# A change to a kernel

A Trainium2 kernel in Tile for eight cores. Each change is traced through the code before it is run; then its result is given, and at the end why.

## The inputs

From the reference program:

~~~python
D_MODEL = 1024
BATCH = 1
SEQ = 512
DEPTH = 1
CHUNK = 64
HG_HEADS = 4
HG_DK = 128
HG_DV = 128
HG_KWIDTH = HG_HEADS * HG_DK
HG_VWIDTH = HG_HEADS * HG_DV
GDN_HEADS = 4
GDN_DK = 128
GDN_DV = 128
GDN_QK = GDN_HEADS * GDN_DK
GDN_V = GDN_HEADS * GDN_DV
CONV_K = 4
PEER_HEADS = 8
PEER_DKEY = 256
PEER_NKEYS = 128
PEER_TOPK = 16
PEER_EXPERTS = PEER_NKEYS * PEER_NKEYS
PEER_BLOCK = 128
EPS = 1e-6
IN_SIZES = (HG_KWIDTH, HG_KWIDTH, HG_VWIDTH, HG_VWIDTH, 2 * GDN_QK + GDN_V, GDN_V, GDN_HEADS, GDN_HEADS, D_MODEL, D_MODEL)
IN_COLS = sum(IN_SIZES)
kernel_name = "hybrid_hgrn2_gdn_peer_adaln"
_drawn_inputs = setup_float32
def setup_float32(seed: int = 0) -> dict:
    key = jax.random.key(0)
    ks = jax.random.split(key, 24)
    f32 = jnp.float32
    nrm = lambda k, shp, s: (jax.random.normal(k, shp, f32) * s)
    dt = jnp.exp(jax.random.uniform(ks[10], (DEPTH, GDN_HEADS), f32, minval=math.log(1e-3), maxval=math.log(1e-1)))
    return {
        'x': nrm(ks[0], (BATCH, SEQ, D_MODEL), 1.0),
        'c': nrm(ks[1], (BATCH, D_MODEL), 1.0),
        'ada_w': nrm(ks[2], (DEPTH, D_MODEL, 6 * D_MODEL), 0.5 * D_MODEL ** -0.5),
        'ada_b': nrm(ks[3], (DEPTH, 6 * D_MODEL), 0.01),
        'norm1_g': 1.0 + nrm(ks[4], (DEPTH, D_MODEL), 0.02),
        'norm2_g': 1.0 + nrm(ks[5], (DEPTH, D_MODEL), 0.02),
        'final_g': 1.0 + nrm(ks[6], (D_MODEL,), 0.02),
        'w_in': nrm(ks[7], (DEPTH, D_MODEL, IN_COLS), D_MODEL ** -0.5),
        'hg_lb_logits': nrm(ks[8], (DEPTH, HG_KWIDTH), 0.5),
        'hg_norm_g': 1.0 + nrm(ks[9], (DEPTH, HG_DV), 0.02),
        'gdn_conv_w': nrm(ks[11], (DEPTH, CONV_K, 2 * GDN_QK + GDN_V), CONV_K ** -0.5),
        'gdn_a_log': jnp.log(jax.random.uniform(ks[12], (DEPTH, GDN_HEADS), f32, minval=1.0, maxval=16.0)),
        'gdn_dt_bias': dt + jnp.log(-jnp.expm1(-dt)),
        'gdn_norm_g': 1.0 + nrm(ks[13], (DEPTH, GDN_DV), 0.02),
        'w_branch_hg': nrm(ks[14], (DEPTH, HG_VWIDTH, D_MODEL), HG_VWIDTH ** -0.5),
        'w_branch_gdn': nrm(ks[15], (DEPTH, GDN_V, D_MODEL), GDN_V ** -0.5),
        'w_out': nrm(ks[16], (DEPTH, D_MODEL, D_MODEL), D_MODEL ** -0.5),
        'peer_wq': nrm(ks[17], (DEPTH, D_MODEL, PEER_HEADS * PEER_DKEY), D_MODEL ** -0.5),
        'peer_subkeys': nrm(ks[18], (DEPTH, PEER_HEADS, 2, PEER_NKEYS, PEER_DKEY // 2), (PEER_DKEY // 2) ** -0.5),
        'peer_u': nrm(ks[19], (DEPTH, PEER_EXPERTS, D_MODEL), D_MODEL ** -0.5),
        'peer_v': nrm(ks[20], (DEPTH, PEER_EXPERTS, D_MODEL), PEER_HEADS ** -0.5),
    }
def setup_float32(seed=0):
    import zlib
    import numpy as np
    out = dict(_drawn_inputs(seed))
    spreads = {}
    factors = {'ada_b': 5.902,
     'norm1_g': 8.0,
     'norm2_g': 53.84,
     'final_g': 7.588,
     'hg_norm_g': 26.225,
     'gdn_a_log': 3.219,
     'gdn_norm_g': 32.762}
    for name, (base, spread) in spreads.items():
        noise = np.random.default_rng([zlib.crc32(name.encode()), seed]).standard_normal(out[name].shape)
        drawn = base * np.exp(spread * noise) if base else spread * noise
        out[name] = __import__('jax').numpy.asarray(drawn.astype(out[name].dtype))
    for name, factor in factors.items():
        out[name] = (out[name] * factor).astype(out[name].dtype)
    return out
def setup_inputs():
    return {k: jnp.asarray(v).astype(jnp.bfloat16) for k, v in setup_float32(0).items()}
~~~

## The kernel

This version passes the check below. Parts that the changes do not touch are left out, as marked.

~~~python
from concourse import mybir
import concourse.bass as bass
import numpy as np
F16 = mybir.dt.float16
F32 = mybir.dt.float32
BF = mybir.dt.bfloat16
I32 = mybir.dt.int32
A = mybir.AluOpType
AF = mybir.ActivationFunctionType
AX = mybir.AxisListType.X
G8 = [list(range(8))]
W8 = ("core_a", "core_b", "hbm")
EPS = 1e-6
def input_shard_spec():
    return {
        "ada_w": (None, W8, None),
        "c": (None, W8),
        "peer_wq": (None, None, W8),
        "peer_subkeys": (None, W8, None, None, None),
        "peer_u": (None, W8, None),
        "peer_v": (None, W8, None),
        "gdn_a_log": (None, ("core_a", "core_b")),
        "gdn_dt_bias": (None, ("core_a", "core_b")),
    }
# ... lines 25 to 43 left out
def kernel(tc, ins, outs):
    nc = tc.nc
    gp = nc.gpsimd
    class Ordered:
        def __init__(self, eng):
            self.eng = eng
        def __getattr__(self, name):
            f = getattr(self.eng, name)
            def call(*a, **k):
                r = f(*a, **k)
                if r is not None and hasattr(r, "ins"):
                    tc.keep_in_program_order(r)
                return r
            return call
    v, sc, pe, sy = Ordered(nc.vector), Ordered(nc.scalar), Ordered(nc.tensor), Ordered(nc.sync)
    ident_np, pack_np, dyn_np = _const_tables()
    identD = nc.inline_tensor(ident_np)
    packD = nc.inline_tensor(pack_np)
    dynD = nc.inline_tensor(dyn_np)
    w_in = ins["w_in"]
    def coll(out, inn, **kw):
        with tc.collective(replica_groups=G8, shared_outs=[out], sems=1) as cc:
            inc = cc.remote_dma_broadcast_einops(out, inn, remote_sem=cc.sems[0], **kw)
            cc.wait_inc(cc.sems[0], inc, acquire=[out])
    def mm(out, lhsT, rhs, start=True, stop=True):
        pe.matmul(out, lhsT=lhsT, rhs=rhs, start=start, stop=stop)
    def tt(e, out, a, b, op=A.mult):
        e.tensor_tensor(out=out, in0=a, in1=b, op=op)
    with tc.sbuf_pool(name="per", bufs=1) as per:
        ppc = tc.tile_pool(name="ps", bufs=5, space=bass.MemoryType.PSUM)
        pp = ppc.__enter__()
        plc = tc.tile_pool(name="lg", bufs=3, space=bass.MemoryType.PSUM)
        plp = plc.__enter__()
        def ps(name, shape=(128, 512), dt=F32):
            return pp.tile(list(shape), dt, name=name, tag="ps")
        def pslong(name, shape=(128, 512), dt=F32):
            return plp.tile(list(shape), dt, name=name, tag="lg")
# ... lines 81 to 83 left out
        slot = (nc.tensor.partition_id() // 2) * 2
        ident = per.tile([128, 128], F16, name="ident")
        identb = per.tile([128, 128], BF, name="identb")
        identf = per.tile([128, 64], F32, name="identf")
        pack = per.tile([128, 128 + 128 + 192 + 7 * 128], F16, name="pack")
        dyn = per.tile([128, 8], F32, name="dyn")
# ... lines 90 to 93 left out
        onesb = per.tile([128, 128], BF, name="onesb")
        mh = per.tile([128, 4], F32, name="mh")
        cA = per.tile([128, 68], F32, name="cA")
        cB = per.tile([128, 18], F32, name="cB")
        mods = per.tile([128, 48], F32, name="mods")
        a2 = per.tile([128, 8], F32, name="a2")
        UT = per.tile([128, 8, 2048], BF, name="UT")
        wq = per.tile([128, 8, 256], BF, name="wq")
        skT = per.tile([128, 2, 128], BF, name="skT")
        x1T = per.tile([128, 8, 64], F32, name="x1T")
        h2T = per.tile([128, 2, 8, 32], F16, name="h2T")
        H2 = per.tile([128, 2, 8, 8, 32], F16, name="H2")
        v.memset(onesb[:], 1.0)
        ph = per.tile([128, 2], F32, name="ph")
        def rstd(pool, name, p, n, scale, eps, parts=128):
            t = pool.tile([parts, n], F32, name=name + "s")
            v.tensor_scalar(out=t[:], in0=p, scalar1=scale, scalar2=eps, op0=A.mult, op1=A.add)
            r = pool.tile([parts, n], F32, name=name + "r")
            tt(gp, r[:], t[:], mh[0:parts, 0:n], A.pow)
            return r
# ... lines 114 to 117 left out
        ada = pa.tile([128, 6144], BF, name="ada")
        cc_t = pa.tile([128, 1], BF, name="cc_t")
        vecA = pa.tile([68, 128], BF, name="vecA")
        vecB = pa.tile([18, 128], BF, name="vecB")
        xt = pa.tile([128, 2, 1024], BF, name="xt")
        xh = pa.tile([3, 1024], BF, name="xh")
        xo = pa2.tile([64, 1024], BF, name="xo")
        Wh = pa.tile([128, 8, 8, 128], BF, name="Wh")
        Wab = pa.tile([128, 8, 8], BF, name="Wab")
        Wg = pa.tile([128, 8, 512], BF, name="Wg")
        Wbh = pa2.tile([128, 4, 1024], BF, name="Wbh")
        Wbg = pa2.tile([128, 4, 1024], BF, name="Wbg")
        Wo = pa2.tile([128, 8, 1024], BF, name="Wo")
        sk = pa2.tile([128, 2, 128], BF, name="sk")
        alog = pa.tile([128, 2], BF, name="alog")
        def wload(j):
            sy.dma_start(out=Wh[:, :, j, :], in_=w_in[0, :, bass.ds(h * 128 + 512 * j, 128)].rearrange("(k p) c -> p k c", p=128))
        dum = pa.tile([128, 512], BF, name="dum")
        gp.memset(dum[:], 0.0)
        gp.memset(mh[:], -0.5)
        gp.memset(ph[:], 0.5)
        attT = pa.tile([128, 2, 128], F16, name="attT")
        def warm_pe(n, lhsT=None, rhs=None):
            pd = pslong("pdum")
            l = dum[:, 0:128] if lhsT is None else lhsT
            r = dum[:] if rhs is None else rhs
            for _ in range(n):
                mm(pd[0:l.shape[-1], 0:r.shape[-1]], l, r)
        sc.dma_start(out=cc_t[:], in_=ins["c"][:, :].rearrange("o p -> p o"))
        sc.dma_start(out=ident[:], in_=identD[:, :])
        sy.dma_start(out=xh[:], in_=ins["x"][0, bass.ds(half * 253, 3), :])
        sy.dma_start(out=ada[:, 0:2048], in_=ins["ada_w"][0, :, 0:2048])
        for t in range(2):
            sy.dma_start(out=xt[:, t, :], in_=ins["x"][0, bass.ds(half * 256 + 128 * t, 128), :])
        gp.dma_start(out=vecA[0:48, :], in_=ins["ada_b"][0, :].rearrange("(r p) -> r p", p=128))
        gp.dma_start(out=vecA[48:56, :], in_=ins["norm1_g"][0, :].rearrange("(r p) -> r p", p=128))
        sy.dma_start(out=vecA[56:68, :], in_=ins["gdn_conv_w"][0].rearrange("t (j c) -> j t c", j=3)[:, :, bass.ds(h * 128, 128)])
        wload(5)
        gp.dma_start(out=alog[:, 0:1], in_=ins["gdn_a_log"][:, :].to_broadcast([128, 1]))
        gp.dma_start(out=alog[:, 1:2], in_=ins["gdn_dt_bias"][:, :].to_broadcast([128, 1]))
        gp.memset(attT[:], 0.0)
        warm_pe(8)
        cf = pa.tile([128, 1], F32, name="cf")
        silc = pa.tile([128, 1], F16, name="silc")
# ... lines 162 to 165 left out
        ssx = pa.tile([128, 2], F32, name="ssx")
        ssh = pa.tile([3, 1], F32, name="ssh")
        sqd = pa.tile([128, 1024], BF, name="sqd")
        sqd2 = pa.tile([128, 1024], BF, name="sqd2")
        sc.activation(out=sqd[0:3, :], in_=xh[:], func=AF.Square, accum_out=ssh[:])
        rsh = rstd(pa, "rsh", ssh[:], 1, 1.0 / 1024, EPS, parts=3)
        mp = pa.tile([128, 16], F32, name="mp")
# ... lines 173 to 176 left out
        mr0 = pa.tile([128, 8, 16], F32, name="mr0")
        coll(mr0[:], mp[:], repeat="R p f -> S p R f")
        v.tensor_copy(Wh[0:1, 0, 4, 0:1], mp[0:1, 0:1])
        wload(4)
        sy.dma_start(out=Wab[:], in_=w_in[0, :, 4096:4104].rearrange("(k p) c -> p k c", p=128))
        sy.dma_start(out=dyn[:], in_=dynD[:, bass.ds(pid * 8, 8)])
        wload(1)
        sy.dma_start(out=pack[:], in_=packD[:, :])
        wload(0)
        wload(6)
        wload(2)
        sy.dma_start(out=ada[:, 2048:6144], in_=ins["ada_w"][0, :, 2048:6144])
        wload(3)
        wload(7)
        sy.dma_start(out=Wg[:], in_=w_in[0, :, bass.ds(h * 512 + 4104, 512)].rearrange("(k p) c -> p k c", p=128))
        sy.dma_start(out=vecB[0:8, :], in_=ins["norm2_g"][0, :].rearrange("(r p) -> r p", p=128))
        sy.dma_start(out=vecB[8:16, :], in_=ins["final_g"][:].rearrange("(r p) -> r p", p=128))
        sy.dma_start(out=vecB[16:17, :], in_=ins["hg_norm_g"][:, :])
        sy.dma_start(out=vecB[17:18, :], in_=ins["gdn_norm_g"][:, :])
        sy.dma_start(out=xo[0:32, :], in_=ins["x"][0, bass.ds(pid * 32, 32), :])
        sy.dma_start(out=xo[32:64, :], in_=ins["x"][0, bass.ds(pid * 32 + 256, 32), :])
        sy.dma_start(out=sk[:], in_=ins["peer_subkeys"][0, 0].rearrange("z n d -> n z d"))
        NT0 = 2
        for q in range(NT0):
            sy.dma_start_transpose(out=UT[:, :, q * 256:(q + 1) * 256], in_=ins["peer_u"][0, q * 256:(q + 1) * 256, :])
        sy.dma_start(out=Wbh[:], in_=ins["w_branch_hg"][0].rearrange("(k p) c -> p k c", p=128))
        sy.dma_start(out=Wbg[:], in_=ins["w_branch_gdn"][0].rearrange("(k p) c -> p k c", p=128))
        pv = ps("pv", (128, 1024), BF)
        pe.transpose(pv[:, 0:68], vecA[:], identb[0:68, 0:68])
# ... lines 206 to 209 left out
        ea = pa.tile([128, 1], F32, name="ea")
        sc.activation(out=ea[:], in_=alog[:, 0:1], func=AF.Exp)
        spd = pa.tile([128, 1], F32, name="spd")
        sc.activation(out=spd[:], in_=ea[:], func=AF.Softplus)
        xn = pa.tile([128, 2, 1024], F16, name="xn")
        xnh = pa.tile([3, 1024], F16, name="xnh")
        v.tensor_scalar(out=xnh[:], in0=xh[:], scalar1=rsh[:], scalar2=None, op0=A.mult)
        dg = pa.tile([128, 12, 128], F16, name="dg")
# ... lines 218 to 235 left out
        a1 = pa.tile([128, 8], F32, name="a1")
        v.scalar_tensor_tensor(out=a1[:], in0=mods[:, 8:16], scalar=1.0, in1=cA[:, 48:56], op0=A.add, op1=A.mult)
        hT = pa.tile([128, 8, 259], F16, name="hT")
        hh = pa.tile([128, 8, 3], F32, name="hh")
# ... lines 240 to 242 left out
        Wab2 = pa.tile([128, 8, 2], F16, name="Wab2")
        Wab3 = pa.tile([128, 8, 2], F32, name="Wab3")
        wtmp = pa.tile([128, 8, 8], F32, name="wtmp")
# ... lines 246 to 258 left out
        tri32 = pa.tile([128, 128], F32, name="tri32")
        gp.tensor_copy(tri32[:], tri16)
        dtb = pa.tile([128, 1], F32, name="dtb")
        gp.tensor_copy(dtb[:], alog[:, 1:2])
        def proj(j, lo, name, p=None, ks=range(8)):
            p = ps(name) if p is None else p
            for k in ks:
                mm(p[:, 0:259 - lo], Wh[:, k, j, :], hT[:, k, lo:259], k == 0, k == 7)
            return p
        ext = pa.tile([128, 3, 259], F16, name="ext")
        tg = pa.tile([128, 3, 256], F16, name="tg")
        kq = pa.tile([128, 2, 256], F16, name="kq")
        vs = pa.tile([128, 256], F16, name="vs")
        sq = pa.tile([128, 2, 256], BF, name="sq")
        ab = pa.tile([128, 2, 2], F32, name="ab")
        pms = pslong("pms")
        pb = pms[:, 16:272]
        F_ = pa.tile([128, 256], F16, name="F_")
        Kt = pa.tile([128, 256], F16, name="Kt")
        Qt = pa.tile([128, 256], F16, name="Qt")
        th = pa.tile([128, 256], F32, name="th")
        tq = pa.tile([128, 256], F16, name="tq")
        def conv_mm(i, j):
            p = ps("cv%d" % i)
            for tap in range(4):
                mm(p[:, 0:256], dg[:, 4 * (j - 4) + tap, :], ext[:, i, tap:tap + 256], tap == 0, tap == 3)
            return p
        def conv_post(i, p):
            sc.activation(out=tg[:, i, :], in_=p[:, 0:256], func=AF.Tanh, scale=0.5)
            o = vs[:] if i == 2 else kq[:, i, :]
            v.scalar_tensor_tensor(out=o, in0=tg[:, i, :], scalar=1.0, in1=p[:, 0:256], op0=A.add, op1=A.mult)
            if i < 2:
                tt(v, sq[:, i, :], o, o)
        def conv_dots(i):
            for t in range(2):
                ts = slice(128 * t, 128 * t + 128)
                mm(pkk[:, 256 * i + 128 * t:256 * i + 128 * t + 128], kq[:, 0, ts], kq[:, i, ts])
            for t in range(2):
                ts = slice(128 * t, 128 * t + 128)
                mm(pms[:, 4 + 2 * i + t:5 + 2 * i + t], sq[:, i, ts], onesb[:, 0:1])
        for t in range(2):
            for k in range(8):
                mm(pms[:, 2 * t:2 * t + 2], hT[:, k, 3 + 128 * t:131 + 128 * t], Wab2[:, k, :], k == 0, k == 7)
        v.tensor_copy(ab[:], pms[:, 0:4].rearrange("p (t c) -> p t c", t=2))
        p5 = proj(5, 0, "pj5")
        spl = pa.tile([128, 2], F32, name="spl")
        sc.activation(out=spl[:], in_=ab[:, :, 1], func=AF.Softplus, bias=dtb[:, 0:1])
        bt = pa.tile([128, 2, 2], F32, name="bt")
        sc.activation(out=bt[:, 1, :], in_=ab[:, :, 0], func=AF.Tanh, scale=0.5)
        beta = bt[:, 0, :]
        ld = pa.tile([128, 2], F32, name="ld")
# ... lines 310 to 312 left out
        ldb = pa.tile([128, 2, 128], F32, name="ldb")
# ... lines 314 to 316 left out
        for t in range(2):
            mm(pb[:, 128 * t:128 * t + 128], ldb[:, t, :], tri32[:])
        mm(pms[:, 8:10], tri32[:], ld[:])
        v.tensor_scalar(out=beta, in0=bt[:, 1, :], scalar1=0.5, scalar2=0.5, op0=A.mult, op1=A.add)
        pkk = pslong("pkk")
        conv_post(0, pc0)
        conv_dots(0)
        bc = pa.tile([128, 2], F32, name="bc")
        v.tensor_copy(bc[:], pms[:, 8:10])
        dec = pa.tile([128, 2, 128], F32, name="dec")
        for t in range(2):
            v.tensor_scalar(out=dec[:, t, :], in0=pb[:, 128 * t:128 * t + 128], scalar1=bc[:, t:t + 1], scalar2=0.0, op0=A.subtract, op1=A.min)
        decT = pa.tile([128, 2, 128], F16, name="decT")
# ... lines 330 to 333 left out
        sk2 = pa.tile([128, 3, 2], F32, name="sk2")
        v.tensor_scalar(out=sk2[:, 0, :], in0=pms[:, 4:6], scalar1=4 * EPS, scalar2=None, op0=A.add)
        v.reciprocal(sk2[:, 1, :], sk2[:, 0, :])
        gk = pa.tile([128, 2, 2], F32, name="gk")
# ... lines 338 to 340 left out
        BT = pa.tile([128, 2, 128], F16, name="BT")
        for t in range(2):
            v.scalar_tensor_tensor(out=BT[:, t, :], in0=pkk[:, 128 * t:128 * t + 128], scalar=g[:, t:t + 1], in1=decT[:, t, :], op0=A.mult, op1=A.mult)
        NB = pa.tile([128, 7, 2, 128], F16, name="NB")
        def mkNB(l, e):
            tt(e, NB[:, l], BT[:], lmask[:, l].unsqueeze(1).to_broadcast([128, 2, 128]))
        mkNB(0, v)
        idb = ident[:].unsqueeze(1).to_broadcast([128, 2, 128])
        Tm = pa.tile([128, 2, 128], F16, name="Tm0")
        TT = pa.tile([128, 2, 128], F16, name="TT0")
# ... lines 351 to 360 left out
        def f_pq():
            proj(0, 3, "", pq, range(4, 8))
            sc.activation(out=tq[:], in_=pq[:, 0:256], func=AF.Tanh, scale=0.5)
            v.scalar_tensor_tensor(out=Qt[:], in0=tq[:], scalar=1.0, in1=pq[:, 0:256], op0=A.add, op1=A.mult)
        def f_p6a():
            box["p6"] = proj(6, 0, "pj6", None, range(4))
        def f_p6b():
            proj(6, 0, "", box["p6"], range(4, 8))
            sc.copy(ext[:, 2, :], box["p6"][:, 0:259])
        def f_hg0():
            hg_small(0)
            tt(v, Qt[:], Qt[:], F_[:])
        v.tensor_scalar(out=ngk, in0=g, scalar1=-1.0, scalar2=None, op0=A.mult)
        sqk = pa.tile([128, 2], F32, name="sqk")
        v.tensor_scalar(out=sk2[:, 2, :], in0=sk2[:, 0, :], scalar1=0.25, scalar2=None, op0=A.mult)
        tt(gp, sqk[:], sk2[:, 2, :], ph[:], A.pow)
        eq = pa.tile([128, 2], F32, name="eq")
        ebT = pa.tile([128, 2, 128], F16, name="ebT")
        e3 = pa.tile([128, 3, 2], F32, name="e3")
        e3i = pa.tile([128, 3, 2], F32, name="e3i")
# ... lines 381 to 384 left out
        aqk = pa.tile([128, 2, 128], F16, name="aqk")
        Vhg = pa.tile([128, 2, 128], F16, name="Vhg")
        Keb = pa.tile([128, 2, 128], F16, name="Keb")
        kd = pa.tile([128, 2, 128], F16, name="kd")
        Vg = pa.tile([128, 2, 128], F16, name="Vg")
        qe = pa.tile([128, 2, 128], F16, name="qe")
        gS = pa.tile([128, 8, 4, 32], F16, name="gS")
        gR = pa2.tile([128, 8, 4, 32], F16, name="gR")
        sgn = pa.tile([128, 2, 256], F32, name="sgn")
        tgo = pa.tile([128, 2, 256], F16, name="tgo")
        Gf = pa.tile([128, 2], F32, name="Gf")
        K7 = pa.tile([128, 2, 128], F16, name="K7")
        S1l = pa.tile([128, 2, 128], F16, name="S1l")
        st = pa.tile([128, 160], F32, name="st")
        stv = st[:, 0:128].bitcast(F16).rearrange("p (a b) -> p a b", a=2)
        def gate(c, ks=range(8)):
            if ks[0] == 0:
                box["gt%d" % c] = ps("pgt%d" % c)
            p = box["gt%d" % c]
            for k in ks:
                mm(p[:, 0:256], Wg[:, k, 128 * c:128 * c + 128], hT[:, k, 3:259], k == 0, k == 7)
            if ks[-1] == 7:
                sc.activation(out=gS[:, :, c, :], in_=p[:, 0:256].rearrange("p (s t) -> p s t", s=8), func=AF.Tanh, scale=0.5)
        box = {}
        def hg_small(li):
            for t in range(2):
                for b in range(4):
                    cs = slice(128 * t + 32 * b, 128 * t + 32 * b + 32)
                    mm(box["pl"][32 * b:32 * b + 32, li, 32 * t:32 * t + 32], Kt[:, cs], Qt[:, cs])
        Gp = F_
        def hg_level(l):
# ... lines 416 to 425 left out
            else:
                for t in range(2):
                    c0 = 128 * t
                    mm(plb[0:64, t, 64:128], Kt[:, c0:c0 + 64], Qt[:, c0 + 64:c0 + 128])
            n = 256 // (2 * m)
            Gv = Gp[:].rearrange("p (n b) -> p n b", b=2)
            Kv = Kt[:].rearrange("p (n b m) -> p n b m", b=2, m=m)
            Qv = Qt[:].rearrange("p (n b m) -> p n b m", b=2, m=m)
            Gn = pa.tile([128, n], F16, name="G%d" % l)
            tt(v, Kv[:, :, 0, :], Kv[:, :, 0, :], Gv[:, :, 1:2].to_broadcast([128, n, m]))
            tt(v, Qv[:, :, 1, :], Qv[:, :, 1, :], Gv[:, :, 0:1].to_broadcast([128, n, m]))
            tt(v, Gn[:], Gv[:, :, 0], Gv[:, :, 1])
            Gp = Gn
        def f_conv1():
            box["c1"] = conv_mm(1, 4)
            return lambda: conv_post(1, box["c1"])
        def f_conv2():
            box["c2"] = conv_mm(2, 6)
            return lambda: conv_post(2, box["c2"])
        def f_ptk():
            p = box["ptk"] = ps("ptk", (128, 2, 128), F16)
            for t in range(2):
                pe.transpose(p[:, t, :], kq[:, 0, 128 * t:128 * t + 128], ident[:])
            sc.activation(out=e3[:], in_=e3i[:], func=AF.Exp)
            def post():
                for t in range(2):
                    v.tensor_scalar(out=Keb[:, t, :], in0=p[:, t, :], scalar1=e3[:, 0, t:t + 1], scalar2=None, op0=A.mult)
                    v.tensor_scalar(out=kd[:, t, :], in0=p[:, t, :], scalar1=e3[:, 2, t:t + 1], scalar2=None, op0=A.mult)
            return post
        def f_qdots():
            conv_dots(1)
            sc.activation(out=ebT[:], in_=pb.rearrange("p (a b) -> p a b", a=2), func=AF.Exp)
            def post():
                v.tensor_scalar(out=eq[:], in0=pms[:, 6:8], scalar1=EPS / 128, scalar2=4 * EPS * EPS / 128, op0=A.mult, op1=A.add)
                v.scalar_tensor_tensor(out=aqk[:], in0=pkk[:, 256:512].rearrange("p (a b) -> p a b", a=2), scalar=1.0 / 128, in1=decT[:], op0=A.mult, op1=A.mult)
                v.scalar_tensor_tensor(out=qe[:], in0=kq[:, 1, :].rearrange("p (a b) -> p a b", a=2), scalar=1.0 / 128, in1=ebT[:], op0=A.mult, op1=A.mult)
            return post
        def f_pvv(t):
            if t == 0:
                box["pvv"] = ps("pvv")
            p = box["pvv"]
            for k in range(8):
                mm(p[:, 128 * t:128 * t + 128], hT[:, k, 3 + 128 * t:131 + 128 * t], Wh[:, k, 2, :], k == 0, k == 7)
            if t == 0:
                return None
            return lambda: sc.copy(Vhg[:], p[:, 0:256].rearrange("p (a b) -> p a b", a=2))
        def f_ptv():
            p = ps("ptv", (128, 2, 128), F16)
            for t in range(2):
                pe.transpose(p[:, t, :], vs[:, 128 * t:128 * t + 128], ident[:])
            def post():
                for t in range(2):
                    sc.activation(out=Vg[:, t, :], in_=p[:, t, :], func=AF.Copy, scale=sqk[:, t:t + 1])
            return post
        def f_pm2():
            p = ps("pm2")
            for j in range(32):
                mm(p[:, j:j + 1], ada[:, 2048 + 128 * j:2176 + 128 * j], silc[:])
            return lambda: v.tensor_copy(st[:, 128:160], p[:, 0:32])
        def f_og(i, j, ks):
            if ks[0] == 0:
                box["og%d" % i] = ps("pg%d" % j)
            p = proj(j, 3, "", box["og%d" % i], ks)
            if ks[-1] < 7:
                return None
            def post():
                sc.activation(out=tgo[:, i, :], in_=p[:, 0:256], func=AF.Tanh, scale=0.5)
                v.scalar_tensor_tensor(out=sgn[:, i, :], in0=tgo[:, i, :], scalar=1.0, in1=p[:, 0:256], op0=A.add, op1=A.mult)
            return post
        def f_k7():
            v.tensor_copy(Gf[:], Gp[:])
            p = ps("pk7", (128, 2, 128), F16)
            for t in range(2):
                pe.transpose(p[:, t, :], Kt[:, 128 * t:128 * t + 128], ident[:])
            return lambda: sc.copy(K7[:], p[:])
        X2 = pa.tile([128, 2, 2, 128], F16, name="X2")
        att6 = pa.tile([128, 6, 64], F32, name="att6")
        att32 = pa.tile([128, 64], F16, name="att32")
        def f_att1():
            pl = box["pl"]
            tt(v, att6[:].rearrange("p l (a b) -> p l a b", a=2), pl[:, 0:6, :].rearrange("p l (a b) -> p l a b", a=2),
               hmask.unsqueeze(2).to_broadcast([128, 6, 2, 32]))
        def f_att2():
            plb = box["plb"]
            with nc.allow_low_precision("one non-zero term per sum"):
                v.tensor_reduce(out=att32[:], in_=att6[:].rearrange("p l f -> p f l"), axis=AX, op=A.add)
            for b in range(2):
                v.tensor_copy(attT[64 * b:64 * b + 32, :, 64 * b + 32:64 * b + 64], plb[64 * b:64 * b + 32, :, 64 * b + 32:64 * b + 64])
            v.tensor_copy(attT[0:64, :, 64:128], plb[0:64, :, 64:128])
        def f_att3():
            for b in range(4):
                v.tensor_copy(attT[32 * b:32 * b + 32, :, 32 * b:32 * b + 32], att32[32 * b:32 * b + 32, :].rearrange("p (a b) -> p a b", a=2))
            v.tensor_scalar(out=X2[:, 0, 0, :], in0=Qt[:, 0:128], scalar1=flag, scalar2=None, op0=A.mult)
            v.tensor_scalar(out=X2[:, 0, 1, :], in0=Qt[:, 128:256], scalar1=flag, scalar2=Gf[:, 0:1], op0=A.mult, op1=A.mult)
        def f_pS():
            p = ps("pS", (128, 2, 128))
            for t in range(2):
                mm(p[:, t, :], K7[:, t, :], Vhg[:, t, :])
            def post():
                sc.copy(S1l[:], p[:])
                v.scalar_tensor_tensor(out=stv[:, 0, :], in0=S1l[:, 0, :], scalar=Gf[:, 1:2], in1=p[:, 1, :], op0=A.mult, op1=A.add)
            return post
        def inv_level(l, Tm, TT, f1, f2):
            pz = ps("pz%d" % l, (128, 4, 128))
            if 2 <= l + 1 <= 6:
                mkNB(l + 1, v)
            for t in range(2):
                mm(pz[:, t, :], NB[:, l, t, :], Tm[:, t, :], True, False)
                mm(pz[:, t, :], ident[:], ident[:], False, True)
            Z = pa.tile([128, 2, 128], F16, name="Z%d" % l, tag="Z%d" % (l % 2))
            sc.copy(Z[:], pz[:, 0:2, :])
            f1()
            TT2 = pa.tile([128, 2, 128], F16, name="TT%d" % l, tag="TT%d" % (l % 2))
            Tm2 = None
            if l < 6:
                ptm = ps("ptm%d" % l, (128, 2, 128))
                for t in range(2):
                    mm(ptm[:, t, :], TT[:, t, :], Z[:, t, :])
                Tm2 = pa.tile([128, 2, 128], F16, name="Tm%d" % l, tag="Tm%d" % (l % 2))
                sc.copy(Tm2[:], ptm[:])
            pt = ps("pt%d" % l, (128, 2, 128))
            for t in range(2):
                mm(pt[:, t, :], Z[:, t, :], TT[:, t, :])
            v.tensor_copy(TT2[:], pt[:])
            f2()
            return Tm2, TT2
        pend = []
        def slot_run(*fs):
            def run():
                old = list(pend)
                pend.clear()
                for f in fs:
                    r = f()
                    if r is not None:
                        pend.append(r)
                for r in old:
                    r()
            return run
        box["pl"] = pslong("pl", (128, 8, 64))
        def hg(l):
            def run():
                if l == 5:
                    box["plb"] = pslong("plb", (128, 2, 128))
                hg_level(l)
            return run
        box["plb"] = None
        def f_vecb():
            p = ps("pvb", (128, 1024), BF)
            pe.transpose(p[:, 0:18], vecB[:], identb[0:18, 0:18])
            def post():
                v.tensor_copy(cB[:], p[:, 0:18])
                v.tensor_scalar(out=ng[:], in0=cB[:, 16:18], scalar1=0.5, scalar2=None, op0=A.mult)
            return post
        ng = pa.tile([128, 2], F32, name="ng")
        fl = [
            (slot_run(f_pq, f_conv1), slot_run(f_p6a, f_hg0)),
            (slot_run(f_p6b, hg(0)), slot_run(hg(1), f_conv2)),
            (slot_run(f_qdots, hg(2)), slot_run(lambda: f_pvv(0), hg(3))),
            (slot_run(lambda: f_pvv(1), hg(4)), slot_run(lambda: f_og(0, 3, range(4)), hg(5))),
            (slot_run(lambda: f_og(0, 3, range(4, 8)), hg(6), f_k7), slot_run(f_pm2, f_ptk, f_att1)),
            (slot_run(f_pS, f_ptv, lambda: gate(0, range(4))), slot_run(f_vecb)),
        ]
        for l in range(1, 7):
            Tm, TT = inv_level(l, Tm, TT, *fl[l - 1])
        gate(0, range(4, 8))
        pwa, pwb = ps("pwa", (128, 2, 128)), ps("pwb", (128, 2, 128))
        vnb = pa.tile([128, 2, 128], F16, name="vnb")
        Wt = pa.tile([128, 2, 128], F16, name="Wt")
        pc = pslong("pc", (128, 4, 128))
        pca, pcb = ps("pca", (128, 128)), ps("pcb", (128, 128))
        C0 = pa.tile([128, 128], F16, name="C0")
        M1T = pa.tile([128, 128], F16, name="M1T")
        M0 = pa.tile([128, 128], F16, name="M0")
        mm(pwb[:, 1, :], TT[:, 1, :], Keb[:, 1, :])
        mm(pwa[:, 0, :], TT[:, 0, :], Vg[:, 0, :])
        mm(pwa[:, 1, :], TT[:, 1, :], Vg[:, 1, :])
        f_og(1, 7, range(3))
        sc.activation(out=Wt[:, 1, :], in_=pwb[:, 1, :], func=AF.Copy, scale=ngk[:, 1:2])
        v.tensor_scalar(out=vnb[:, 0, :], in0=pwa[:, 0, :], scalar1=g[:, 0:1], scalar2=None, op0=A.mult)
        v.tensor_scalar(out=vnb[:, 1, :], in0=pwa[:, 1, :], scalar1=g[:, 1:2], scalar2=None, op0=A.mult)
        mm(pcb[:], Wt[:, 1, :], kd[:, 1, :])
        mm(pca[:], kd[:, 0, :], vnb[:, 0, :])
        f_og(1, 7, range(3, 5))
        v.scalar_tensor_tensor(out=M1T[:], in0=ident[:], scalar=e3[:, 1, 1:2], in1=pcb[:], op0=A.mult, op1=A.add)
        sc.copy(C0[:], pca[:])
        mm(pc[:, 3, :], kd[:, 1, :], vnb[:, 1, :], True, False)
        og1 = f_og(1, 7, range(5, 8))
        mm(pc[:, 3, :], M1T[:], C0[:], False, True)
        mm(pwb[:, 0, :], TT[:, 0, :], Keb[:, 0, :])
        sc.copy(stv[:, 1, :], pc[:, 3, :])
        allst = pa2.tile([128, 8, 160], F32, name="allst")
        coll(allst[:], st[:], repeat="R p f -> S p R f")
        allh = allst[:].bitcast(F16).rearrange("p r f -> p (r f)")
        sc.activation(out=Wt[:, 0, :], in_=pwb[:, 0, :], func=AF.Copy, scale=ngk[:, 0:1])
        og1()
        f_att2()
        f_att3()
        mm(pc[:, 2, :], kd[:, 0, :], Wt[:, 0, :])
        v.scalar_tensor_tensor(out=M0[:], in0=ident[:], scalar=e3[:, 1, 0:1], in1=pc[:, 2, :], op0=A.mult, op1=A.add)
        pX = ps("pX", (128, 4, 128))
        for t in range(2):
            mm(pX[:, t, :], Wt[:, t, :], aqk[:, t, :])
        Xg = pa.tile([128, 2, 128], F16, name="Xg")
        tt(v, Xg[:], pX[:, 0:2, :], qe[:], A.add)
        v.tensor_copy(Wo[0:1, 0, 0:1], Xg[0:1, 0, 0:1])
        sy.dma_start(out=Wo[:, 0:4, :], in_=ins["w_out"][0, 0:512].rearrange("(k p) c -> p k c", p=128))
        gate(1)
        slot_run()()
        mm(pX[:, 2, :], M0[:], Xg[:, 1, :])
        v.tensor_scalar(out=X2[:, 1, 0, :], in0=Xg[:, 0, :], scalar1=flag, scalar2=None, op0=A.mult)
        v.tensor_scalar(out=X2[:, 1, 1, :], in0=pX[:, 2, :], scalar1=flag, scalar2=None, op0=A.mult)
        gate(2)
        po = [pslong("po%d" % i, (128, 256)) for i in range(2)]
        pst = ps("pst")
        osq = pa.tile([128, 2, 256], BF, name="osq")
        yS = pa2.tile([128, 8, 2, 32], F16, name="yS")
        yR = pa2.tile([128, 8, 2, 32], F16, name="yR")
        yt = pa.tile([128, 2, 256], F32, name="yt")
        for i in range(2):
            for t in range(2):
                o = po[i][:, 128 * t:128 * t + 128]
                if i == 0:
                    mm(o, Vhg[:, t, :], attT[:, t, :], True, False)
                    if t:
                        mm(o, S1l[:, 0, :], Qt[:, 128:256], False, False)
                else:
                    mm(o, vnb[:, t, :], aqk[:, t, :], True, False)
                    if t:
                        mm(o, C0[:], Xg[:, 1, :], False, False)
                mm(o, allh[:, bass.ds(slot * 320 + 128 * i, 128)], X2[:, i, t, :], False, True)
            sc.activation(out=osq[:, i, :], in_=po[i][:], func=AF.Square)
        for i in range(2):
            for t in range(2):
                mm(pst[:, 2 * i + t:2 * i + t + 1], osq[:, i, 128 * t:128 * t + 128], onesb[:, 0:1])
        so = pa.tile([128, 4], F32, name="so")
        ro = pa.tile([128, 4], F32, name="ro")
        v.tensor_scalar(out=so[:, 0:2], in0=pst[:, 0:2], scalar1=1.0 / 128, scalar2=4 * EPS, op0=A.mult, op1=A.add)
        v.scalar_tensor_tensor(out=so[:, 2:4], in0=pst[:, 2:4], scalar=1.0 / 128, in1=eq[:], op0=A.mult, op1=A.add)
        tt(gp, ro[:], so[:], mh[:, 0:4], A.pow)
        for i in range(2):
            v.scalar_tensor_tensor(out=yt[:, i, :], in0=po[i][:], scalar=ng[:, i:i + 1], in1=sgn[:, i, :], op0=A.mult, op1=A.mult)
        pxo = ps("pxo", (128, 8, 64), BF)
        for k in range(8):
            pe.transpose(pxo[:, k, :], xo[:, 128 * k:128 * k + 128], identb[0:64, 0:64])
        sc.copy(x1T[:], pxo[:])
        psk = ps("psk", (128, 2, 128), BF)
        for z in range(2):
            pe.transpose(psk[:, z, :], sk[:, z, :], identb[:])
        sc.copy(skT[:], psk[:])
        gate(3)
        rob = pa.tile([128, 4, 128], F16, name="rob")
        v.tensor_copy(rob[:], ro[:].unsqueeze(2).to_broadcast([128, 4, 128]))
        pro = ps("pro", (128, 4, 128))
        for i in range(4):
            mm(pro[:, i, :], rob[:, i, :], ident[:])
        for i in range(2):
            tt(v, yS[:, :, i, :], yt[:, i, :].rearrange("p (s t) -> p s t", s=8), pro[:, 2 * i:2 * i + 2, :].rearrange("p a b -> p (a b)").rearrange("p (s t) -> p s t", s=8))
        with tc.collective(replica_groups=G8, shared_outs=[gR[:], yR[:]], sems=1) as cc:
            inc = cc.remote_dma_broadcast_einops(gR[:], gS[:], remote_sem=cc.sems[0], rearrange="R p S c t -> S p R c t")
            inc += cc.remote_dma_broadcast_einops(yR[:], yS[:], remote_sem=cc.sems[0], rearrange="R p S c t -> S p R c t")
            cc.wait_inc(cc.sems[0], inc, acquire=[gR[:], yR[:]])
        v.tensor_reduce(out=mods[:, 16:48], in_=allst[:, :, 128:160].rearrange("p r f -> p f r"), axis=AX, op=A.add)
        v.scalar_tensor_tensor(out=mods[:, 16:48], in0=mods[:, 16:48], scalar=0.5, in1=cA[:, 16:48], op0=A.mult, op1=A.add)
        v.scalar_tensor_tensor(out=a2[:], in0=mods[:, 32:40], scalar=1.0, in1=cB[:, 0:8], op0=A.add, op1=A.mult)
        gth = pa2.tile([128, 8], F32, name="gth")
        v.tensor_scalar(out=gth[:], in0=mods[:, 16:24], scalar1=0.5, scalar2=None, op0=A.mult)
        warm_pe(5, lhsT=yS[:, 0].rearrange("p c t -> p (c t)"), rhs=Wbh[:, 0, 0:512])
        p1c.__exit__(None, None, None)
        pvc = tc.sbuf_pool(name="pV", bufs=1, side="left", reuse_waits="tile")
        pvp = pvc.__enter__()
        Vt = pvp.tile([128, 16, 1024], BF, name="Vt")
        def vload(q):
            sy.dma_start(out=Vt[:, 2 * q:2 * q + 2, :], in_=ins["peer_v"][0, 256 * q:256 * q + 256].rearrange("(k p) c -> p k c", p=128))
        v.tensor_copy(Wo[0:1, 4, 0:1], yS[0:1, 0, 0, 0:1])
        sy.dma_start(out=Wo[:, 4:8, :], in_=ins["w_out"][0, 512:1024].rearrange("(k p) c -> p k c", p=128))
        v.tensor_copy(wq[0:1, 0, 0:1], yS[0:1, 0, 0, 0:1])
        v.tensor_copy(Vt[0:1, 0, 0:1], yS[0:1, 0, 0, 0:1])
        sy.dma_start(out=wq[:], in_=ins["peer_wq"][0].rearrange("(k p) c -> p k c", p=128))
        for q in range(2):
            vload(q)
        yv = yR[:].rearrange("p (h e) c t -> p h e c t", e=2)
        gv = gR[:].rearrange("p (h e) c t -> p h e c t", e=2)
        mg = pa2.tile([128, 2, 2, 4, 32], F16, name="mg")
        mt = pa2.tile([128, 2, 2, 2, 4, 32], F16, name="mt")
        for hb in range(2):
            for i, W in enumerate((Wbh, Wbg)):
                p = ps("pbr%d%d" % (i, hb), (128, 2, 4, 32))
                for j in range(4):
                    for hh_ in range(4):
                        c0 = 512 * hb + 128 * j
                        mm(p[:, :, j, :], W[:, hh_, c0:c0 + 128], yv[:, hh_, :, i, :], hh_ == 0, hh_ == 3)
                v.scalar_tensor_tensor(out=mt[:, i, hb], in0=gv[:, 2 * i + hb], scalar=1.0, in1=p[:], op0=A.add, op1=A.mult)
            tt(v, mg[:, hb], mt[:, 0, hb], mt[:, 1, hb], A.add)
        yg = pa2.tile([128, 8, 64], F32, name="yg")
        yp = pa2.tile([128, 8, 64], F32, name="yp")
        xsq = pa2.tile([128, 8, 64], BF, name="xsq")
        pn = pslong("pn")
        pyl = [ps("py%d" % hf, (128, 4, 64)) for hf in range(2)]
        def wo(hf, ks):
            for j in range(4):
                for k in ks:
                    mm(pyl[hf][:, j, :], Wo[:, k, 512 * hf + 128 * j:512 * hf + 128 * j + 128], mg[:, k // 4, :, k % 4, :], k == 0 and j == 0, k == 7 and j == 3)
        wo(0, range(4))
        wo(1, range(4))
        for hf in range(2):
            js = slice(4 * hf, 4 * hf + 4)
            py = pyl[hf]
            wo(hf, range(4, 8))
            tt(v, yp[:, js, :], py[:], gth[:, js].unsqueeze(2).to_broadcast([128, 4, 64]))
            tt(v, x1T[:, js, :], x1T[:, js, :], yp[:, js, :], A.add)
            sc.activation(out=xsq[:, js, :], in_=x1T[:, js, :], func=AF.Square)
            tt(v, yg[:, js, :], x1T[:, js, :], a2[:, js].unsqueeze(2).to_broadcast([128, 4, 64]))
        warm_pe(2, lhsT=mg[:, 1, 1].rearrange("p c t -> p (c t)"), rhs=Wo[:, 0, 0:512])
        for k in range(8):
            mm(pn[0:64, 0:1], xsq[:, k, :], onesb[:, 0:1], k == 0, k == 7)
        rn = rstd(pa2, "rn", pn[0:64, 0:1], 1, 1.0 / 1024, EPS, parts=64)
        rnb = pa2.tile([64, 128], F32, name="rnb")
        v.tensor_copy(rnb[:], rn[:].to_broadcast([64, 128]))
        prn = ps("prn")
        mm(prn[:, 0:64], rnb[:], identf[0:64, :])
        for e in range(2):
            es_ = slice(32 * e, 32 * e + 32)
            tt(v, yg[:, :, es_], yg[:, :, es_], prn[:, es_].unsqueeze(1).to_broadcast([128, 8, 32]))
            tt(v, h2T[:, e], yg[:, :, es_], mods[:, 24:32].unsqueeze(2).to_broadcast([128, 8, 32]), A.add)
        with tc.collective(replica_groups=G8, shared_outs=[H2[:, 0], H2[:, 1]], sems=2) as cc:
            for e in range(2):
                inc = cc.remote_dma_broadcast_einops(H2[:, e].rearrange("p r k t -> p r (k t)"), h2T[:, e].rearrange("p k t -> p (k t)"),
                                                     remote_sem=cc.sems[e], repeat="R p f -> S p R f")
            for e in range(2):
                cc.wait_inc(cc.sems[e], inc, acquire=[H2[:, e]])
        for q in range(NT0, 8):
            sy.dma_start_transpose(out=UT[:, :, q * 256:(q + 1) * 256], in_=ins["peer_u"][0, q * 256:(q + 1) * 256, :])
        warm_pe(5, lhsT=h2T[:, 0, 0:4].rearrange("p k t -> p (k t)"), rhs=Wo[:, 0, 0:512])
        p2c.__exit__(None, None, None)
        plc.__exit__(None, None, None)
        ppc.__exit__(None, None, None)
        with tc.sbuf_pool(name="pB", bufs=1, side="right", reuse_waits="tile") as pb_, \
                tc.tile_pool(name="psu", bufs=2, space=bass.MemoryType.PSUM) as psu, \
                tc.tile_pool(name="psg", bufs=2, space=bass.MemoryType.PSUM) as psg, \
                tc.tile_pool(name="psv", bufs=4, space=bass.MemoryType.PSUM) as psv:
            def pt_(pool, name, shape=(128, 512), dt=F32):
                return pool.tile(list(shape), dt, name=name, tag="t")
            def hcols(k):
                return H2[:, :, :, k, :]
            act = pb_.tile([128, 16, 512], F16, name="act")
            nu = 0
            def uphase(n):
                nonlocal nu
                for il in range(nu, min(16, nu + n)):
                    p = pt_(psu, "pu%d" % il)
                    for k in range(8):
                        mm(p[:], UT[:, k, 128 * il:128 * il + 128], hcols(k), k == 0, k == 7)
                    sc.activation(out=act[:, il, :], in_=p[:], func=AF.Gelu)
                nu = min(16, nu + n)
            iokey = pb_.tile([128, 128], I32, name="iokey")
# ... lines 781 to 786 left out
            codef = pb_.tile([128, 50], F32, name="codef")
            codei = pb_.tile([128, 50], I32, name="codei")
# ... lines 789 to 791 left out
            def scores(e):
                for t in range(2):
                    psc.append(pt_(psv, "psc%d%d" % (e, t), (128, 2, 128)))
                    for z in range(2):
                        c0 = 256 * e + 128 * t
                        mm(psc[-1][:, z, :], qT[:, z, c0:c0 + 128], skT[:, z, :])
            def lists(e, hook=lambda: None):
                def tl(name, shape, dt):
                    return pb_.tile(shape, dt, name="%s%d" % (name, e), tag=name)
# ... lines 801 to 842 left out
                L = tl("L", [128, 3, 2, 16], F16)
# ... lines 844 to 866 left out
            LR = [pb_.tile([128, 3, 32], F16, name="LR%d" % e) for e in range(2)]
            LTs = [pb_.tile([16, 8, 3, 32], F16, name="LT%d" % e) for e in range(2)]
            def send_lists(e, L):
                LT = LTs[e]
                for t in range(2):
                    pL = pt_(psg, "pL%d%d" % (e, t), (128, 3, 128), F16)
                    for q in range(3):
                        pe.transpose(pL[0:16, q, :], L[:, q, t, :], ident[:])
                    sc.copy(LT[:, 4 * t:4 * t + 4, :, :].rearrange("p s q t -> p q s t"), pL[0:16, :, :].rearrange("p q (s t) -> p q s t", s=4))
                coll(LR[e][:].rearrange("p q t -> p (q t)"), LT[:].rearrange("p s q t -> p s (q t)"), rearrange="R k S f -> S (R k) f")
            GS = [pb_.tile([128, 8, 16, 32], F16, name="GS%d" % e) for e in range(2)]
            GR = [pb_.tile([128, 8, 16, 32], F16, name="GR%d" % e) for e in range(2)]
            iop = iota.rearrange("p (a b) -> p a b", b=2).unsqueeze(1).to_broadcast([128, 8, 64, 2])
            def routing_start(e):
                LD = pb_.tile([128, 3, 32, 2], F16, name="LD%d" % e, tag="LD")
                v.tensor_copy(LD[:], LR[e][:].unsqueeze(3).to_broadcast([128, 3, 32, 2]))
                return LD
            def routing_v(e, LD, g):
                a_ = pb_.tile([128, 8, 128], F16, name="oA%d%d" % (e, g), tag="oA%d" % g)
                b_ = pb_.tile([128, 8, 128], F16, name="oB%d%d" % (e, g), tag="oB%d" % g)
                def bc2(q):
                    return LD[:, q, 8 * g:8 * g + 8, :].unsqueeze(2).to_broadcast([128, 8, 64, 2])
                av = a_[:].rearrange("p t (a b) -> p t a b", b=2)
                bv = b_[:].rearrange("p t (a b) -> p t a b", b=2)
                tt(v, av, iop, bc2(1), A.is_equal)
                tt(v, av, av, bc2(0))
                tt(v, bv, iop, bc2(2), A.is_equal)
                return a_, b_
            def routing_p(e, g, ab):
                for q in range(2):
                    p = pt_(psg, "pG%d" % (8 * e + 2 * g + q), (128, 4, 128))
                    for t in range(4):
                        mm(p[:, t, :], ab[1][:, 4 * q + t, :], ab[0][:, 4 * q + t, :])
                    t0 = 8 * g + 4 * q
                    sc.copy(GS[e][:, :, :, t0:t0 + 4], p[:].rearrange("p t (s i) -> p s i t", s=8))
            def send_g(e):
                coll(GR[e][:].rearrange("p r i t -> p r (i t)"), GS[e][:].rearrange("p s i t -> p s (i t)"), rearrange="R p S f -> S p R f")
            def weigh(e):
                for g in range(4):
                    av = act[:, 4 * g:4 * g + 4, 256 * e:256 * e + 256].rearrange("p i (r t) -> p i r t", r=8)
                    tt(v, av, av, GR[e][:, :, 4 * g:4 * g + 4, :].rearrange("p r i t -> p i r t"))
            def vphase(e, ds, oS):
                for d in ds:
                    p = pt_(psv, "pV%d%d" % (e, d), (128, 256))
                    for il in range(16):
                        mm(p[:], Vt[:, il, 128 * d:128 * d + 128], act[:, il, 256 * e:256 * e + 256], il == 0, il == 15)
                    sc.copy(oS[:, :, d - ds[0], :], p[:].rearrange("p (s t) -> p s t", s=8))
            def vsend(oS, oR):
                coll(oR[:].rearrange("p r d t -> p r (d t)"), oS[:].rearrange("p s d t -> p s (d t)"), rearrange="R p S f -> S p R f")
            def vsum(e, ds, oR, x2, x2q, x2g, pnf, pfo):
                n = len(ds)
                d0 = ds[0]
                pz = pt_(psu, "pz%d%d" % (e, d0), (128, 8, 32))
                for r in range(8):
                    mm(pz[:, 0:n, :], ident[:], oR[:, r], r == 0, r == 7)
                for d in ds:
                    v.scalar_tensor_tensor(out=x2[:, d, :], in0=pz[:, d - d0, :], scalar=mods[:, 40 + d:41 + d],
                                           in1=x1T[:, d, 32 * e:32 * e + 32], op0=A.mult, op1=A.add)
                xs = x2[:, d0:d0 + n, :]
                tt(v, x2q[:, d0:d0 + n, :], xs, xs)
                tt(v, x2g[:, d0:d0 + n, :], xs, cB[:, 8 + d0:8 + d0 + n].unsqueeze(2).to_broadcast([128, n, 32]))
            def vnorm(ds, x2, x2q, x2g, pnf, pfo):
                for d in ds:
                    mm(pnf[0:32, 0:1], x2q[:, d, :], onesb[:, 0:1], d == 0, d == 7)
                for d in ds:
                    pe.transpose(pfo[d // 4][0:32, 128 * (d % 4):128 * (d % 4) + 128], x2g[:, d, :], identb[:])
            def finish(e, x2g, pnf, pfo):
                t = pb_.tile([32, 1], F32, name="rft%d" % e)
                v.tensor_scalar(out=t[:], in0=pnf[0:32, 0:1], scalar1=1.0 / 1024, scalar2=EPS, op0=A.mult, op1=A.add)
                rf = pb_.tile([32, 1], F32, name="rf%d" % e)
                tt(gp, rf[:], t[:], mh[0:32, 0:1], A.pow)
                fo = pb_.tile([32, 1024], BF, name="fo%d" % e)
                sc.activation(out=fo[:, 0:512], in_=pfo[0][0:32, :], func=AF.Copy, scale=rf[:])
                v.tensor_scalar(out=fo[:, 512:1024], in0=pfo[1][0:32, :], scalar1=rf[:], scalar2=None, op0=A.mult)
                fa = UT[0:32, :, 1024 * e:1024 * e + 1024]
                coll(fa, fo[:], repeat="R p f -> S p R f")
                nc.sync.dma_start(out=outs[0][0, 256 * e:256 * e + 256, :].rearrange("(r t) d -> t r d", r=8), in_=fa)
            def xtiles(e):
                return (pb_.tile([128, 8, 32], F32, name="x2%d" % e), pb_.tile([128, 8, 32], BF, name="x2q%d" % e),
                        pb_.tile([128, 8, 32], BF, name="x2g%d" % e), pt_(psu, "pnf%d" % e),
                        [pt_(psg, "pfo%d%d" % (e, i), (128, 512), BF) for i in range(2)])
            def opair(e, i, n):
                return [pb_.tile([128, 8, n, 32], F16, name="o%s%d%d" % (c, e, i)) for c in "SR"]
            qT = pb_.tile([128, 2, 512], F16, name="qT")
# ... lines 951 to 963 left out
            def vrest():
                v.tensor_copy(Vt[0:1, 4, 0:1], LR[0][0:1, 0, 0:1])
                for q in range(2, 8):
                    vload(q)
# ... lines 968 to 970 left out
            LD = routing_start(0)
# ... lines 972 to 976 left out
            LD = routing_start(1)
# ... lines 978 to 1012 left out
~~~

## The check

Each version is built for the chip and then run in the instruction-level simulator with its race detector on. The run must end, and the outputs must be finite and agree with the reference within bounds. A version can fail by a data race, a semaphore race, a deadlock, NaN or inf, wrong values, a read of memory that it has not written, or a refusal by the build. The simulator fills memory that was never written with NaN and refuses most reads of bytes that still belong to an earlier tile. Tile gives a tile its slot at its first write; tiles of one tag take their slots in the order in which the code first writes them, while other ready work may be reordered; a deadlock over slots is found when the kernel is built.

## Change 1, to the kernel above

~~~diff
--- before.py
+++ after.py
@@ -478,7 +478,7 @@
                     sc.activation(out=Vg[:, t, :], in_=p[:, t, :], func=AF.Copy, scale=sqk[:, t:t + 1])
             return post
         def f_pm2():
-            p = ps("pm2")
+            p = pms[:, 320:352]
             for j in range(32):
                 mm(p[:, j:j + 1], ada[:, 2048 + 128 * j:2176 + 128 * j], silc[:])
             return lambda: v.tensor_copy(st[:, 128:160], p[:, 0:32])
@@ -582,12 +582,11 @@
             (slot_run(f_p6b, hg(0)), slot_run(hg(1), f_conv2)),
             (slot_run(f_qdots, hg(2)), slot_run(lambda: f_pvv(0), hg(3))),
             (slot_run(lambda: f_pvv(1), hg(4)), slot_run(lambda: f_og(0, 3, range(4)), hg(5))),
-            (slot_run(lambda: f_og(0, 3, range(4, 8)), hg(6), f_k7), slot_run(f_pm2, f_ptk, f_att1)),
-            (slot_run(f_pS, f_ptv, lambda: gate(0, range(4))), slot_run(f_vecb)),
+            (slot_run(lambda: f_og(0, 3, range(4, 8))), slot_run(hg(6), f_k7, f_ptk, f_att1)),
+            (slot_run(f_ptv), slot_run(f_pS, f_pm2)),
         ]
         for l in range(1, 7):
             Tm, TT = inv_level(l, Tm, TT, *fl[l - 1])
-        gate(0, range(4, 8))
         pwa, pwb = ps("pwa", (128, 2, 128)), ps("pwb", (128, 2, 128))
         vnb = pa.tile([128, 2, 128], F16, name="vnb")
         Wt = pa.tile([128, 2, 128], F16, name="Wt")
@@ -599,17 +598,17 @@
         mm(pwb[:, 1, :], TT[:, 1, :], Keb[:, 1, :])
         mm(pwa[:, 0, :], TT[:, 0, :], Vg[:, 0, :])
         mm(pwa[:, 1, :], TT[:, 1, :], Vg[:, 1, :])
-        f_og(1, 7, range(3))
         sc.activation(out=Wt[:, 1, :], in_=pwb[:, 1, :], func=AF.Copy, scale=ngk[:, 1:2])
         v.tensor_scalar(out=vnb[:, 0, :], in0=pwa[:, 0, :], scalar1=g[:, 0:1], scalar2=None, op0=A.mult)
         v.tensor_scalar(out=vnb[:, 1, :], in0=pwa[:, 1, :], scalar1=g[:, 1:2], scalar2=None, op0=A.mult)
         mm(pcb[:], Wt[:, 1, :], kd[:, 1, :])
         mm(pca[:], kd[:, 0, :], vnb[:, 0, :])
-        f_og(1, 7, range(3, 5))
         v.scalar_tensor_tensor(out=M1T[:], in0=ident[:], scalar=e3[:, 1, 1:2], in1=pcb[:], op0=A.mult, op1=A.add)
         sc.copy(C0[:], pca[:])
+        slot_run()()
+        f_att2()
         mm(pc[:, 3, :], kd[:, 1, :], vnb[:, 1, :], True, False)
-        og1 = f_og(1, 7, range(5, 8))
+        f_og(1, 7, range(3))
         mm(pc[:, 3, :], M1T[:], C0[:], False, True)
         mm(pwb[:, 0, :], TT[:, 0, :], Keb[:, 0, :])
         sc.copy(stv[:, 1, :], pc[:, 3, :])
@@ -617,9 +616,8 @@
         coll(allst[:], st[:], repeat="R p f -> S p R f")
         allh = allst[:].bitcast(F16).rearrange("p r f -> p (r f)")
         sc.activation(out=Wt[:, 0, :], in_=pwb[:, 0, :], func=AF.Copy, scale=ngk[:, 0:1])
-        og1()
-        f_att2()
-        f_att3()
+        og1 = f_og(1, 7, range(3, 8))
+        fvb = f_vecb()
         mm(pc[:, 2, :], kd[:, 0, :], Wt[:, 0, :])
         v.scalar_tensor_tensor(out=M0[:], in0=ident[:], scalar=e3[:, 1, 0:1], in1=pc[:, 2, :], op0=A.mult, op1=A.add)
         pX = ps("pX", (128, 4, 128))
@@ -627,13 +625,16 @@
             mm(pX[:, t, :], Wt[:, t, :], aqk[:, t, :])
         Xg = pa.tile([128, 2, 128], F16, name="Xg")
         tt(v, Xg[:], pX[:, 0:2, :], qe[:], A.add)
-        v.tensor_copy(Wo[0:1, 0, 0:1], Xg[0:1, 0, 0:1])
-        sy.dma_start(out=Wo[:, 0:4, :], in_=ins["w_out"][0, 0:512].rearrange("(k p) c -> p k c", p=128))
-        gate(1)
-        slot_run()()
+        v.tensor_copy(Wo[0:1, 0, 0:1], M0[0:1, 0:1])
+        sy.dma_start(out=Wo[:, 0:6, :], in_=ins["w_out"][0, 0:768].rearrange("(k p) c -> p k c", p=128))
+        gate(0)
         mm(pX[:, 2, :], M0[:], Xg[:, 1, :])
         v.tensor_scalar(out=X2[:, 1, 0, :], in0=Xg[:, 0, :], scalar1=flag, scalar2=None, op0=A.mult)
         v.tensor_scalar(out=X2[:, 1, 1, :], in0=pX[:, 2, :], scalar1=flag, scalar2=None, op0=A.mult)
+        fvb()
+        og1()
+        f_att3()
+        gate(1)
         gate(2)
         po = [pslong("po%d" % i, (128, 256)) for i in range(2)]
         pst = ps("pst")
@@ -696,8 +697,8 @@
         Vt = pvp.tile([128, 16, 1024], BF, name="Vt")
         def vload(q):
             sy.dma_start(out=Vt[:, 2 * q:2 * q + 2, :], in_=ins["peer_v"][0, 256 * q:256 * q + 256].rearrange("(k p) c -> p k c", p=128))
-        v.tensor_copy(Wo[0:1, 4, 0:1], yS[0:1, 0, 0, 0:1])
-        sy.dma_start(out=Wo[:, 4:8, :], in_=ins["w_out"][0, 512:1024].rearrange("(k p) c -> p k c", p=128))
+        v.tensor_copy(Wo[0:1, 6, 0:1], yS[0:1, 0, 0, 0:1])
+        sy.dma_start(out=Wo[:, 6:8, :], in_=ins["w_out"][0, 768:1024].rearrange("(k p) c -> p k c", p=128))
         v.tensor_copy(wq[0:1, 0, 0:1], yS[0:1, 0, 0, 0:1])
         v.tensor_copy(Vt[0:1, 0, 0:1], yS[0:1, 0, 0, 0:1])
         sy.dma_start(out=wq[:], in_=ins["peer_wq"][0].rearrange("(k p) c -> p k c", p=128))
~~~

### Trace

1. Hunks in order.
 - `f_pm2` writes `pms[:, 320:352]` (tag "lg") instead of its own "ps" tile.
 - The `fl` entries for levels 5 and 6 are regrouped: `hg(6)` and `f_k7` move to the second slot of level 5, and `f_pm2` and `f_pS` to the second slot of level 6. `f_vecb` and the early half of `gate(0)` leave the list.
 - `gate(0, range(4, 8))` is dropped.
 - The pieces of `f_og(1, 7, ...)` become `range(3)` and `range(3, 8)`, placed later.
 - `slot_run()()` and `f_att2()` move ahead of `pc`. `fvb = f_vecb()` is new, while `fvb()`, `og1()` and `f_att3()` come after `X2`.
 - The `Wo` load splits as blocks 0:6 and 6:8 instead of 0:4 and 4:8, and the first touch reads `M0`.

2. Do the columns of `pm2` overlap others in `pms`? `pms` is 512 fp32 wide, one bank. Its printed users are 0:4, 4:8, 8:10 and `pb = pms[:, 16:272]`, so 320:352 is disjoint. `p` is a slice, then `p[:, j:j+1]` and `p[:, 0:32]` slice it again, as `pb[:, 128*t:...]` does. For j = 0 the matmul writes column 320, for j = 16 column 336, for j = 31 column 351.

3. Each of these matmuls has start True, and the Trainium skill's PSUM page says this clears the written bits of the whole bank on the quadrants written, not the data. An accumulation open in `pms` would be broken. The only multi-step one is `mm(pms[:, 2*t:2*t+2], ..., k == 0, k == 7)`, closed before `p5`. All other groups there are single matmuls, and the 32 columns never add. The last earlier readers, `ebT` and `eq`, belong to level 3, and a same-bank pair on two engines inside one tensor is ordered by Tile. Nothing is lost.

4. Does the longer life of `pms` starve tag "lg" (3 slots)? First writes run `pms`, `pkk`, `pl`, `plb`, `pc`, `po0`, `po1`.
 - `plb` is first written by `hg(5)`, level 4 second slot. `pms` and `pl` are live; `pkk` had its last printed reader, `aqk`, in the `f_qdots` post, run as old work in level 3's second slot. `plb` takes that slot.
 - `pc` is first written by `mm(pc[:, 3, :], kd[:, 1, :], ...)`. By then `f_att1` (level 5) has read `pl`, `slot_run()()` has read `pms`, and `f_att2()` has read `plb`. All three slots free without needing a later instruction.
 - `po0` and `po1` take the other two. No cycle exists here.

5. Tag "ps" (5 slots), tiles still awaiting a reader at each first write.
 - Entering level 5: `og0`. `pz5` is read by `Z`. The first slot finishes `og0` and pends its post. `ptm5` and `pt5` are read at once. The second slot adds `pk7` and `ptk`: three live. Then the old `og0` post runs.
 - Level 6: `pz6` makes three with `pk7` and `ptk`; `ptv` is at most a fourth. Old posts copy `K7`, `Keb` and `kd`. `pt6` joins `ptv`. In the second slot `pS` is written, then the `ptv` post runs.
 - Afterwards: `pS`, `pwb`, `pwa`, `pcb`, `pca` are five at most, and `pwa` is freed by the two `vnb` lines before `pca` needs `vnb`. `pS` leaves at `slot_run()()`, so `pg7` joins only `pwb`.
 - Then `pwb` is read by `Wt[:, 0, :]`, leaving `pg7`, `pvb`, `pX`, `pgt0`: four. `pX`, `pvb` and `pg7` are read before `gate(1)`. Five is never exceeded.

6. Does every moved producer still precede its consumer?
 - `f_pS` reads `K7` and `Vhg`. `K7` is copied by the old post in level 6's first slot; `f_pS` is in the second. `Vhg` was copied in level 4.
 - `mm(pwb[:, 1, :], TT[:, 1, :], Keb[:, 1, :])` needs `Keb`: written in level 6's first slot. `Vg` comes from the `ptv` post in level 6's second slot, ahead of `pwa`.
 - `f_k7` takes `Gf` from `Gp` and transposes `Kt` right after `hg(6)`, the same relative order as before. Part of `hg_level` is left out.
 - `f_att1` needs `pl[:, 0:6]`; the levels that could write it run earlier than level 5's second slot, except `hg(6)`, which directly precedes it.

7. Is `st` complete when sent? Column block `stv[:, 0, :]` is written by the `pS` post and `st[:, 128:160]` by the `pm2` post, both inside `slot_run()()`. `stv[:, 1, :]` is copied from `pc[:, 3, :]`. All three lines precede `coll(allst[:], st[:], ...)`. The pended list held exactly those two posts, since level 6's second slot had cleared `ptv`'s. A missing post would have left part of `st` unwritten at the send; none is missing.

8. `f_og` pieces. `range(3)` starts with 0, so `box["og1"]` is made and None is returned as `ks[-1]` is 2. `range(3, 8)` reuses it, k = 3..7, stop at 7, and returns `post`. Between them PE writes `pc` and `pwb`, other banks. In `pc`, the pair True/False and False/True on block 3 is interrupted only by the `pg7` matmuls, so its bits survive; block 2 starts after block 3 was copied.

9. Late posts. `fvb()` fills `cB` and `ng`; `ng` is first read in the `yt` line, `cB` in `a2`, both later. `og1()` fills `sgn[:, 1]`, read by `yt`. `f_att3()` fills the diagonal blocks of `attT` and `X2[:, 0]`, first read in the `po` loop, after `gate(2)`. `att32` comes from `f_att2()` earlier. `gate(0)` uses the default eight k and writes `gS[:, :, 0, :]` before the collective; gates 1, 2 and 3 remain.

10. `Wo`: 768 rows give 6 blocks into 0:6; rows 768:1024 give 2 blocks into 6:8. All eight are written, no overlap. `v.tensor_copy(Wo[0:1, 0, 0:1], M0[0:1, 0:1])` is [1,1] to [1,1] in SBUF, and `M0` is written just above by `scalar_tensor_tensor`. Touch and DMA write the same bytes, which Tile orders as write after write.

11. Collectives, their `sems` and their waits are textually unchanged; no wait was removed with the moved blocks, and no SBUF tile was added. The riskiest new access is `f_pm2` into the long-lived `pms`, closed by `slot_run()()` and `f_att2()` standing before the first write of `pc`. The forecast is that the version passes, with the small remaining doubt lying in the lines left out.

Verdict before the run: it passes the check (chance of passing: 90 in 100).

### Result

The version passed the check.

## Why change 1 passed

A near version deadlocked:

~~~text
concourse.bass_interp.DeadlockException: Deadlock detected!
Tile pwa_805 (needed by I-816, InstMatmult from kernel.py::53) is waiting for a slot of tag 'ps' of pool 'ps' (bufs=5); all of that tag's slots are held by pS_767, pgt0_751, pm2_770, pvb_765, pwb_806.
If the tiles on a line above must be live at the same time, raise bufs= for their tag or give some of them another tag.
Core 0, ins I-817, InstMatmult from kernel.py::53 deadlocked waiting for instruction I-816, InstMatmult from kernel.py::53 to start in instruction I-817
Core 0, ins I-819, InstTensorScalarPtr from kernel.py::53 deadlocked waiting for instruction I-816, InstMatmult from kernel.py::53 to complete in instruction I-819
[cut]
~~~

From that version to this one:

~~~diff
--- before.py
+++ after.py
@@ -479,5 +479,5 @@
             return post
         def f_pm2():
-            p = ps("pm2")
+            p = pms[:, 320:352]
             for j in range(32):
                 mm(p[:, j:j + 1], ada[:, 2048 + 128 * j:2176 + 128 * j], silc[:])
@@ -584,5 +584,5 @@
             (slot_run(lambda: f_pvv(1), hg(4)), slot_run(lambda: f_og(0, 3, range(4)), hg(5))),
             (slot_run(lambda: f_og(0, 3, range(4, 8))), slot_run(hg(6), f_k7, f_ptk, f_att1)),
-            (slot_run(f_ptv, lambda: gate(0, range(3))), slot_run(f_vecb, f_pS, f_pm2)),
+            (slot_run(f_ptv), slot_run(f_pS, f_pm2)),
         ]
         for l in range(1, 7):
@@ -618,4 +618,5 @@
         sc.activation(out=Wt[:, 0, :], in_=pwb[:, 0, :], func=AF.Copy, scale=ngk[:, 0:1])
         og1 = f_og(1, 7, range(3, 8))
+        fvb = f_vecb()
         mm(pc[:, 2, :], kd[:, 0, :], Wt[:, 0, :])
         v.scalar_tensor_tensor(out=M0[:], in0=ident[:], scalar=e3[:, 1, 0:1], in1=pc[:, 2, :], op0=A.mult, op1=A.add)
@@ -627,8 +628,9 @@
         v.tensor_copy(Wo[0:1, 0, 0:1], M0[0:1, 0:1])
         sy.dma_start(out=Wo[:, 0:6, :], in_=ins["w_out"][0, 0:768].rearrange("(k p) c -> p k c", p=128))
-        gate(0, range(3, 8))
+        gate(0)
         mm(pX[:, 2, :], M0[:], Xg[:, 1, :])
         v.tensor_scalar(out=X2[:, 1, 0, :], in0=Xg[:, 0, :], scalar1=flag, scalar2=None, op0=A.mult)
         v.tensor_scalar(out=X2[:, 1, 1, :], in0=pX[:, 2, :], scalar1=flag, scalar2=None, op0=A.mult)
+        fvb()
         og1()
         f_att3()
~~~

The message names tag 'ps' with bufs=5 and its five holders. A tile whose release needs an instruction behind the stalled one cannot give up its slot. The place at risk was the first write of `pwa`.

In the near version the last slot ran `f_vecb, f_pS, f_pm2`, and `gate(0, range(3))` had opened `pgt0`. The posts reading `pvb`, `pS` and `pm2` sat in `pend` until `slot_run()()`, after the `pwa` matmuls; `pgt0` was finished only by `gate(0, range(3, 8))`. With `pwb` that makes five, exactly the holders the message lists, so I-816 never starts.

Here `p = pms[:, 320:352]` puts `pm2` in a bank already held; `fvb = f_vecb()` and `gate(0)` come after `pwb` is read by `Wt[:, 0, :]`. At `pwa` only `pS` and `pwb` are held. `pwa`, `pcb` and `pca` bring it to five at most, and `slot_run()()` then frees `pS`. Later `pg7`, `pvb`, `pX` and `pgt0` make four.

Sharing `pms` is sound: columns 320:352 are disjoint from 0:10 and 16:272. A start clears bits over the whole bank (Trainium skill, PSUM page), but no accumulation is open there by then.

The original kernel ran `f_pS` one slot earlier, so its post was done by `pwa`, and finished gate 0 before `pwa`.

On a chip. No chip run of this version is shown, and a pass in the simulator leaves that open.

The trace in hindsight. Step 5 decided it: its count of "ps" tiles, five at most around `pca` and four around `gate(0)`, agrees with a recount, and it is the tag on which the near version deadlocked.

Step 11 overstates the need where it says the `pms` access is "closed by `slot_run()()` and `f_att2()` standing before the first write of `pc`": on the printed lines `pl` is last read by `f_att1` in level 5, so its slot is already free for `pc`. The two lines matter for `po0` and `po1`: `pc` gives up its own slot once `M0` has read it, and one more must come from `pms` or `plb`.

Step 4's list of first writes omits `pdum` from `warm_pe`, which holds nothing by then. Step 6 is loose where it says that `hg(6)` directly precedes `f_att1`: `f_k7` and `f_ptk` stand between them, and neither touches `pl`. Step 6 also rests partly on `hg_level`, partly left out. The pass settles that doubt for the simulator.

To carry over. When pieces of deferred work are regrouped, list the PSUM tiles of each tag still awaiting a reader at every first write, and check that fewer than the tag's `bufs` of them have a reader that stands after that write.
